# A change to a kernel

A Trainium2 kernel in raw Bass. Each change is traced through the code before it is run; then its result is given, and at the end why.

## The inputs

From the reference program:

~~~python
D_MODEL = 1024
BATCH = 1
SEQ = 512
DEPTH = 2
ATT_WIDTH = D_MODEL // 2
ATT_DIM = 64
ATT_HEADS = ATT_WIDTH // ATT_DIM
ATT_KV_HEADS = 2
KV_WIDTH = ATT_KV_HEADS * ATT_DIM
ROPE_DIM = ATT_DIM // 4
ROPE_THETA = 500000.0
CMP_BLOCK = 32
CMP_STRIDE = 16
SEL_BLOCK = 64
SEL_TOPK = 16
WINDOW = 512
Q_BLOCK = 128
FORCE_BONUS = 1.0e4
M_WIDTH = D_MODEL - ATT_WIDTH
M_HEADS = 4
M_DIM = M_WIDTH // M_HEADS
M_CHUNK = 64
M_CONV = 4
D_FF = ((8 * D_MODEL // 3 + 127) // 128) * 128
FFN_CONV = 3
RMS_EPS = 1e-6
IN_SIZES = (ATT_WIDTH, KV_WIDTH, KV_WIDTH, KV_WIDTH, KV_WIDTH, KV_WIDTH, KV_WIDTH,
            3 * ATT_HEADS, 2 * M_WIDTH, M_WIDTH, 2 * M_HEADS, M_WIDTH)
IN_COLS = sum(IN_SIZES)
kernel_name = 'hybrid_nsa_mlstm_convffn_adaln'
_drawn_inputs = setup_inputs
def setup_inputs(seed: int = 0) -> dict:
    key = jax.random.key(seed)
    ks = jax.random.split(key, 24)
    n = jax.random.normal
    L_ = DEPTH
    x = n(ks[0], (BATCH, SEQ, D_MODEL), jnp.float32)
    c = n(ks[1], (BATCH, D_MODEL), jnp.float32)
    offset = jax.random.randint(ks[2], (BATCH, 1), 0, 4096, dtype=jnp.int32)
    positions = offset + jnp.arange(SEQ, dtype=jnp.int32)[None, :]
    f_bias = jnp.linspace(3.0, 6.0, M_HEADS, dtype=jnp.float32)[None, :] + 0.1 * n(ks[3], (L_, M_HEADS))
    i_bias = 0.1 * n(ks[4], (L_, M_HEADS))
    return {
        'x': x,
        'c': c,
        'positions': positions,
        'norm1_g': 1.0 + 0.05 * n(ks[5], (L_, D_MODEL)),
        'norm2_g': 1.0 + 0.05 * n(ks[6], (L_, D_MODEL)),
        'ada_w': n(ks[7], (L_, D_MODEL, 6 * D_MODEL)) * (0.5 * D_MODEL ** -0.5),
        'ada_b': 0.02 * n(ks[8], (L_, 6 * D_MODEL)),
        'w_in': n(ks[9], (L_, D_MODEL, IN_COLS)) * D_MODEL ** -0.5,
        'cmp_pos': 0.1 * n(ks[10], (L_, 2, CMP_BLOCK, ATT_DIM)),
        'cmp_w1': n(ks[11], (L_, 2, CMP_BLOCK * ATT_DIM, ATT_DIM)) * (CMP_BLOCK * ATT_DIM) ** -0.5,
        'cmp_w2': n(ks[12], (L_, 2, ATT_DIM, ATT_DIM)) * ATT_DIM ** -0.5,
        'att_norm_g': 1.0 + 0.05 * n(ks[13], (L_, ATT_WIDTH)),
        'm_conv_w': n(ks[14], (L_, M_CONV, 2 * M_WIDTH)) * M_CONV ** -0.5,
        'm_conv_b': 0.02 * n(ks[15], (L_, 2 * M_WIDTH)),
        'm_gate_b': jnp.concatenate([i_bias, f_bias], axis=-1),
        'm_norm_g': 1.0 + 0.05 * n(ks[16], (L_, M_WIDTH)),
        'w_out': n(ks[17], (L_, D_MODEL, D_MODEL)) * D_MODEL ** -0.5,
        'ffn_up': n(ks[18], (L_, D_MODEL, 2 * D_FF)) * D_MODEL ** -0.5,
        'ffn_conv_w': n(ks[19], (L_, FFN_CONV, D_FF)) * FFN_CONV ** -0.5,
        'ffn_conv_b': 0.02 * n(ks[20], (L_, D_FF)),
        'ffn_down': n(ks[21], (L_, D_FF, D_MODEL)) * D_FF ** -0.5,
        'final_g': 1.0 + 0.05 * n(ks[22], (D_MODEL,)),
    }
def setup_inputs(seed=0):
    import zlib
    import numpy as np
    out = dict(_drawn_inputs(seed))
    spreads = {}
    factors = {'norm2_g': 2.8, 'att_norm_g': 3.295, 'm_conv_b': 8.0, 'm_norm_g': 3.756, 'ffn_conv_b': 8.0}
    for name, (base, spread) in spreads.items():
        noise = np.random.default_rng([zlib.crc32(name.encode()), seed]).standard_normal(out[name].shape)
        drawn = base * np.exp(spread * noise) if base else spread * noise
        out[name] = __import__('jax').numpy.asarray(drawn.astype(out[name].dtype))
    for name, factor in factors.items():
        out[name] = (out[name] * factor).astype(out[name].dtype)
    return out
~~~

## The kernel

This version passes the check below. Parts that the changes do not touch are left out, as marked.

~~~python
from contextlib import ExitStack
import numpy as np
import concourse.bass as bass
from concourse import mybir
dt = mybir.dt
F32, F32R, BF16 = dt.float32, dt.float32r, dt.bfloat16
ALU = mybir.AluOpType
ACT = mybir.ActivationFunctionType
AX = mybir.AxisListType
P = 128
D = 1024
T = 512
# ... lines 13 to 17 left out
NH, DH, NG = 8, 64, 2
R = NH // NG
MH, MD = 4, 128
# ... lines 21 to 31 left out
PARS = [("ada_b", 48), ("norm1_g", KD), ("norm2_g", KD), ("m_conv_w", 4 * KD), ("cmp_pos", CB),
        ("ffn_conv_b", KF), ("m_conv_b", KD), ("ffn_conv_w", 3 * KF), ("att_norm_g", KD // 2),
        ("m_norm_g", KD // 2)]
AB, N1, N2, MW, CP, FB, MB, FW, MG = (sum(n for _, n in PARS[:i]) for i in range(9))
NPAR = sum(n for _, n in PARS)
U_QKV, U_MV, U_MO, U_MQK, U_OUT, U_UP, U_DOWN, UNITS = 0, 6, 8, 10, 14, 18, 40, 52
SLOT = 2048
RAW, HI = 3, 2
AUNITS = 24
ARING = 4
EARLY = 8
DOWN_K = [(0, 8), (8, 15), (15, 22)]
# ... lines 44 to 49 stand in the diff
T_BANK = (4, 5, 7, 6)
NW = NH * TT
BH = 2
NB = NH // BH
BW = BH * TT
W_OFF = [0, 512, 896, 1152]
W_ALL = 1280
NEXT_AT = {20: 0, 21: 1, 22: 2, 23: 3, 24: 4, 26: 5, 28: 6, 30: 7}
def slot_of(u):
    return (u + (u >= U_DOWN)) % RAW
def slot_need(u):
    before = [v for v in range(u) if slot_of(v) == slot_of(u)]
    return before[-1] + 1 if before else max(v for v in range(UNITS) if slot_of(v) == slot_of(u)) - UNITS + 1
def build(nc, x, c, positions, norm1_g, norm2_g, ada_w, ada_b, w_in, cmp_pos, cmp_w1, cmp_w2,
          att_norm_g, m_conv_w, m_conv_b, m_gate_b, m_norm_g, w_out, ffn_up, ffn_conv_w,
          ffn_conv_b, ffn_down, final_g, out):
    ctx = ExitStack()
    with ctx:
        cursor = [16512]
        def place(name, shape, dtype=F32, at=None):
            size = int(np.prod(shape[1:])) * (2 if dtype == BF16 else 4)
            if at is None:
                at = cursor[0]
# ... lines 73 to 79 stand in the diff
        h_lo = place("h_lo", [P, KD, T], F32R)
        raw_at = cursor[0]
        w_raw = place("w_raw", [P, RAW, SLOT])
        w_lo = place("w_lo", [P, RAW, SLOT], F32R, at=raw_at)
        w_hi = place("w_hi", [P, HI, SLOT], F32R)
        sq = place("sq", [P, T])
        diag = place("diag", [P, TT, P], at=cursor[0] - 4 * T)
        hm_at = cursor[0]
        hm = place("hm", [P, 3, T])
# ... lines 89 to 95 stand in the diff
        ones = place("ones", [P, P])
        eps = place("eps", [P, 1])
        ms = place("ms", [P, TT])
        root = place("root", [P, TT])
        tiny = place("tiny", [P, 1])
        par_all = place("par_all", [P, 4, P])
        par = place("par", [P, NPAR])
        cact = place("cact", [P, KD])
        mod = place("mod", [P, 48])
        am = place("am", [P, 2, KD])
        cos = place("cos", [P, TT, 2, HALF])
        sin = place("sin", [P, TT, 2, HALF])
        cmask = place("cmask", [P, TT, NCP])
        gate_b = place("gate_b", [MH, L, 2])
        ada_at = cursor[0]
        a_raw = place("a_raw", [P, 2, SLOT])
        union = cursor[0]
        hid_hi = place("hid_hi", [P, KF, T], F32R)
        hid_lo = place("hid_lo", [P, KF, T], F32R)
        end = cursor[0]
# ... lines 116 to 118 left out
            def place(self, name, shape, dtype=F32):
                size = (int(np.prod(shape[1:])) * 4 + 31) // 32 * 32
                t = place(name, shape, dtype, at=self.at)
                self.at += size
                assert self.at <= self.stop, (name, self.at - self.stop)
                return t
        mix = Region(union, end)
        tok_at = mix.at
        tok = mix.place("tok", [P, NJ, TT, P])
        qk = place("qk", [P, NJ, T], F32R, at=tok_at)
        mw = place("mw", [P, 3, T], at=tok_at)
        mws = place("mws", [P, 2, W_ALL], at=tok_at + 3 * T * 4)
        v_sw = mix.place("v_sw", [P, TT, 2, NG, DH + 1])
        v_m = mix.place("v_m", [P, TT, MH, MD + 1])
        mixt_at = mix.at
        mixt = mix.place("mixt", [P, TT, D])
        a_mix = place("a_mix", [P, 2, SLOT], at=mixt_at)
        a_slot = [a_raw[:, 0, :], a_raw[:, 1, :], a_mix[:, 0, :], a_mix[:, 1, :]]
        mqk_at = mix.at
# ... lines 138 to 144 stand in the diff
        pT = place("pT", [P, TT, 2, P], at=late)
        gif = mix.place("gif", [P, TT, NGATE + 2 * MH])
        asum0 = place("asum0", [P, 2, T], at=mixt_at - 8256)
        a_mqk = place("a_mqk", [P, 2, SLOT], at=mqk_at)
        a_tok = place("a_tok", [P, 2, SLOT], at=tok_at + 16384)
        a_early = a_slot + [a[:, i, :] for a in (a_mqk, a_tok) for i in range(2)]
        xtok = place("xtok", [P, TT, D], at=tok_at)
        otok = place("otok", [P, TT, D], at=mixt_at)
        prow = place("prow", [P, 4, P], at=late)
        pos_i = place("pos_i", [P, TT], dt.int32, at=late + 4096)
        ang = place("ang", [P, TT, HALF], at=late + 4096 + 64)
        angn = place("angn", [P, TT, HALF], at=late + 4096 + 64 + 128)
        posf = place("posf", [P, TT], at=late + 4096 + 64 + 256)
        invf = place("invf", [P, HALF], at=late + 4096 + 64 + 288)
        over = place("over", [P, TT, HALF], at=late + 4096 + 64 + 320)
# ... lines 160 to 166 stand in the diff
        csc = place("csc", [P, TT, NH, NCP], at=hm_at)
        hidk = att.place("hidk", [DH, NG, NCP])
        hidv = att.place("hidv", [DH, NG, 4, NCP])
        kcmp = att.place("kcmp", [P, NG, NCP])
        vcmp = att.place("vcmp", [P, NG, R, DH])
        w2 = att.place("w2", [DH, 2, DH])
        cmx = att.place("cmx", [P, TT, NH])
        csum = att.place("csum", [P, TT, NH])
        nmx = att.place("nmx", [P, NB, TT, BH, 2])
        coef = att.place("coef", [P, 2, TT])
        acol = att.place("acol", [P, 2, TT, MH])
# ... lines 178 to 181 left out
        ffn = Region(ada_at, union)
        fy = ffn.place("fy", [P, 2, T])
        ft = ffn.place("ft", [P, 2, T])
        psum = ctx.enter_context(nc.psum_tensor("psum", [P, 8, T], F32))
# ... lines 186 to 217 left out
        s_qm0, s_qm = sem("s_qm0"), sem("s_qm")
# ... lines 219 to 261 left out
        for i, tile in enumerate(tiles):
            row = 0
            for name, src in tile:
                loads.append((i, row, src))
                where[name] = i * P + row
                row += src.shape[0]
            assert row <= P
            tile_rows.append(row)
# ... lines 270 to 373 left out
        def _(pool):
            g = nc.gpsimd
            g.memset(ident[:], 0.0)
# ... lines 377 to 379 left out
            g.memset(ones[:], 1.0)
# ... lines 381 to 383 left out
            for m in (ident, identb):
# ... lines 385 to 394 left out
            def low(l, u, i=0):
                pool.wait_ge(s_hi, l * UNITS + i * BODY + (u + 1))
                g.tensor_tensor(w_lo[:, slot_of(u), :], w_raw[:, slot_of(u), :],
                                w_hi[:, u % HI, :].bitcast(F32), ALU.subtract).then_inc(s_lo, 1)
            def low_part(l, u, n):
                pool.wait_ge(s_hi, l * UNITS + u + 1)
                g.tensor_tensor(w_lo[:, slot_of(u), 0:n], w_raw[:, slot_of(u), 0:n],
                                w_hi[:, u % HI, 0:n].bitcast(F32), ALU.subtract).then_inc(s_lo, 1)
            def square(first, norm, c8):
                pool.wait_ge(s_xu, first + c8 + 1)
                if c8 == 0:
                    pool.wait_ge(s_ss, norm)
                    g.tensor_tensor(hm[:, 2, :], xT[:, 0, :], xT[:, 0, :], ALU.mult)
                else:
                    g.tensor_tensor(sq[:], xT[:, c8, :], xT[:, c8, :], ALU.mult)
# ... lines 410 to 414 left out
                    pool.drain()
            for c8 in range(KD - 2):
                square(0, 0, c8)
            with pool.Fori(0, L) as l:
                low(l, 0)
                pool.wait_ge(s_ss, 2 * l + 1)
                low(l, 1)
                g.memset(v_sw[:, :, :, :, DH:DH + 1], 1.0)
                g.memset(v_m[:, :, :, MD:MD + 1], 1.0)
                pool.drain().then_inc(s_vone, 1)
                for u in range(2, 16):
                    if u == U_OUT + 1:
                        unit_used(pool, l, U_OUT - 1)
                        for h in range(BH, NH):
                            q = qk[0:DH, h, :].bitcast(F32)
                            g.tensor_tensor(qm[0:DH, h, :], q, ones[0:DH, 0:1].broadcast_to([DH, T]), ALU.mult)\
                                .then_inc(s_qm, 1)
                    if u in (4, 5):
                        low_part(l, u, 4 * 288)
                    else:
                        low(l, u)
                for h in range(NH):
                    pool.wait_ge(s_gated, l * NH + h + 1)
                    o3 = mixt[:, :, h * DH:(h + 1) * DH]
                    for br in range(2):
                        g.tensor_tensor(o3, o3, t12[:, h % 2, br], ALU.add)
                        if br == 0:
                            pool.drain()
                    pool.drain()
                    if h >= 1:
                        pool.wait_ge(s_asq, l * NH + h)
                    g.tensor_tensor(sqb[:], o3, o3, ALU.mult).then_inc(s_comb, 1)
# ... lines 447 to 453 left out
                def hidden_low(l, f, i, idx):
                    pool.wait_ge(s_fhi, l * KF + i * BODY + (f + 1))
                    g.tensor_tensor(hid_lo[:, bass.ds(idx, 1), :], ft[:, f % 2:f % 2 + 1, :],
                                    hid_hi[:, bass.ds(idx, 1), :].bitcast(F32), ALU.subtract)\
# ... lines 458 to 478 left out
        def _(act):
            s = nc.scalar
            act.dma_start(pos_i[:], positions[0].rearrange("(t p) -> p t", p=P),
                          allow_slow_non_contiguous=True).then_inc(s_pos, 16)
            for i, row, src in sorted(loads, key=lambda x: -x[0]):
                act.dma_start(prow[row:row + src.shape[0], i, :], src).then_inc(s_par, 16)
            def rope_tables():
                act.wait_ge(s_ang, 1)
                for i in range(2):
                    s.activation(sin[:, :, i, :], ang[:], ACT.Sin)
                act.wait_ge(s_ang, 2)
                for i in range(2):
# ... lines 491 to 497 stand in the diff
                    if late is not None and i == 0:
                        act.wait_ge(s_ag, late)
                    if i == 0:
                        act.wait_ge(s_ss, norm)
                    s.activation(hm[:, i, :], xT[:, KD - 2 + i, :], ACT.Square).then_inc(s_sql, 1)
                s.activation(tiny[:], eps[:], ACT.Sqrt)
            def high(l, u, i=0, n=SLOT):
                r = slot_of(u)
                before = sum(slot_of(v) == r for v in range(u))
                per = sum(slot_of(v) == r for v in range(UNITS))
                act.wait_ge(s_w[r], l * (32 * per) + i * (32 * BODY // RAW) + 32 * (before + 1))
                act.wait_ge(s_used, l * UNITS + i * BODY + (u - 1 + CREDIT))
                s.activation(w_hi[:, u % HI, 0:n], w_raw[:, r, 0:n], ACT.Copy).then_inc(s_hi, 1)
# ... lines 511 to 529 left out
            for c8 in range(KD):
                act.wait_ge(s_xT, c8 + 1)
                s.activation(xT[:, c8, :], bank[c8 % 6], ACT.Copy).then_inc(s_xu, 1)
            last_squares(0, 0)
            with act.Fori(0, L) as l:
# ... lines 535 to 544 left out
                def high_of(j, scale):
                    act.wait_ge(s_tp, l * NJ + (j - J_K + 4 if j >= J_K else j + 8) + 1)
                    b = T_BANK[(j - J_K + 4 if j >= J_K else j + 8) % 4]
                    s.activation(qk[:, j, :], bank[b], ACT.Copy, scale=scale).then_inc(s_thi, 1)
# ... lines 549 to 553 left out
                for u in range(U_OUT):
# ... lines 555 to 561 left out
                    if u == U_MV + 1:
                        for t in range(TT):
                            projected(act, l, 3, t)
                            s.activation(v_m[:, t, :, 0:MD], bank[t].rearrange("p (h d) -> p h d", h=MH), ACT.Copy)\
                                .then_inc(s_mvev, 1)
                    if u == U_MQK + 3:
                        act.wait_ge(s_col, l + 1)
                        cols = bank[6][:, 0:2 * TT * MH].rearrange("p (i t h) -> p i t h", i=2, t=TT)
                        s.activation(acol[:, 0], cols[:, 0], ACT.Copy)
                        s.activation(acol[:, 1], cols[:, 1], ACT.Exp, scale=-1.0).then_inc(s_acol, 1)
                    if u < U_OUT - 1:
                        high(l, u + 2, n=width(u + 2))
                    if u == 1:
                        for t in range(TT):
                            projected(act, l, 0, t)
                            s.activation(tok[:, 0:NH, t, :].rearrange("p h (s d) -> p h s d", s=2),
                                         bank[t].rearrange("p (h s d) -> p h s d", h=NH, s=1)
                                         .broadcast_to([P, NH, 2, DH]), ACT.Copy).then_inc(s_qev, 1)
                    if u >= U_MQK:
                        unit_used(act, l, u)
                        if u == U_OUT - 1:
                            s.activation(qm[0:DH, 0:BH, :], qk[0:DH, 0:BH, :].bitcast(F32), ACT.Copy)\
                                .then_inc(s_qm0, 1)
                        for c8 in (2 * (u - U_MQK), 2 * (u - U_MQK) + 1):
                            conv_first(c8)
                            if c8 >= MH:
                                s.activation(craw[c8 - MH], bank[c8 % 4], ACT.Copy).then_inc(s_craw, 1)
                    if u == U_MQK:
                        act.wait_ge(s_hid, l + 1)
                        hid_ps = bank[4][0:DH, 0:4 * NCP].rearrange("p (i g n) -> p i g n", i=2, g=NG)
                        s.activation(hidk[:, :, 0:NC], hid_ps[:, 0, :, 0:NC], ACT.Silu)
                        for gr in range(NG):
                            last = s.activation(hidv[:, gr, :, 0:NC],
                                                hid_ps[:, 1, gr:gr + 1, 0:NC].broadcast_to([DH, 4, NC]), ACT.Silu)
                        last.then_inc(s_hids, 1)
                    if u == U_MQK + 1:
                        for c8 in (0, 1):
                            conv_silu(c8)
                        act.wait_ge(s_ib, l + 1)
                        s.activation(fe[:], fe[:], ACT.Exp, scale=-1.0)
                        act.drain()
                        s.activation(fe[:], fe[:], ACT.Ln, bias=ones[0:MH, 0:1]).then_inc(s_ln, 1)
                        for t in range(TT):
                            act.wait_ge(s_csub, l * TT + t + 1)
                            s.activation(csc[:, t], csc[:, t], ACT.Exp).then_inc(s_cexp, 1)
                def max_rows(b):
                    act.wait_ge(s_nr, l * NB + b + 1)
                    s.activation(qm[DH:DH + 2, BH * b:BH * (b + 1), :], psum[DH:DH + 2, 6:6 + BH, :], ACT.Copy)\
                        .then_inc(s_nrow, 1)
                max_rows(0)
                def evacuate(h):
                    act.wait_ge(s_PV, l * NW + TT * h + TT)
                    if h:
                        act.wait_ge(s_oT, l * NH + h)
                    s.activation(ot[:], psum[0:DH + 1, 4:6, :], ACT.Copy).then_inc(s_oev, 1)
                for z in range(NW):
                    if z % TT == 1 and z > TT:
                        evacuate(z // TT - 1)
                    if z % BW == BW - 1 and z < NW - 1:
                        max_rows(z // BW + 1)
                    if z == 2:
# ... lines 623 to 633 left out
                def mixer_high(c8):
                    act.wait_ge(s_mT, l * KD + c8 + 1)
                    s.activation(h_hi[:, c8, :], bank[c8 % 4], ACT.Copy,
# ... lines 637 to 671 left out
                def hidden_step(l, f, i, idx):
# ... lines 673 to 680 left out
                    s.activation(hid_hi[:, bass.ds(idx, 1), :], ft[:, f % 2:f % 2 + 1, :], ACT.Copy)\
# ... lines 682 to 693 left out
            for c8 in range(KD):
                act.wait_ge(s_yT, c8 + 1)
                s.activation(otok[:, :, c8 * P:(c8 + 1) * P],
                             bank[c8 % 4].rearrange("p (t n) -> p t n", t=TT), ACT.Copy).then_inc(s_yev, 1)
        @block.vector
        def _(dve):
# ... lines 700 to 709 left out
            v.tensor_tensor(ang[:], posf[:].unsqueeze(2).broadcast_to([P, TT, HALF]),
                            invf[:].unsqueeze(1).broadcast_to([P, TT, HALF]), ALU.mult)
            dve.drain()
            MAGIC = 12582912.0
            v.tensor_scalar(angn[:], ang[:], float(1 / (2 * np.pi)), MAGIC, ALU.mult, ALU.add)
            dve.drain()
            v.tensor_scalar(angn[:], angn[:], MAGIC, None, ALU.subtract)
            for step in (C1, C2, C3):
                dve.drain()
                v.scalar_tensor_tensor(out=ang[:], in0=angn[:], scalar=-step, in1=ang[:], op0=ALU.mult, op1=ALU.add)
# ... lines 720 to 723 left out
            v.tensor_scalar(over[:], angn[:], PI, -float(2 * np.pi), ALU.is_gt, ALU.mult)
# ... lines 725 to 733 left out
            def rstd(n):
# ... lines 735 to 740 left out
                v.tensor_tensor(diag[:], ident[:].unsqueeze(1).broadcast_to([P, TT, P]),
                                ms[:].unsqueeze(2).broadcast_to([P, TT, P]), ALU.mult).then_inc(s_dg, 1)
                dve.wait_ge(s_rb, n + 1)
            def norm(l, n, chunks, which):
                rstd(n)
                shift = (0, 24)[which]
                for c8 in range(KD + 1):
                    if c8 < KD:
                        if c8 >= 3:
                            dve.wait_ge(s_hlo, chunks + c8 - 2)
                        v.scalar_tensor_tensor(out=hm[:, c8 % 3, :], in0=xT[:, c8, :],
                                               scalar=am[:, which, c8:c8 + 1], in1=bank[7],
                                               op0=ALU.mult, op1=ALU.mult).then_inc(s_hm, 1)
                    if c8 >= 1:
                        b = c8 - 1
                        dve.wait_ge(s_hhi, chunks + b + 1)
                        v.scalar_tensor_tensor(out=h_lo[:, b, :], in0=hm[:, b % 3, :],
                                               scalar=mod[:, shift + b:shift + b + 1],
                                               in1=h_hi[:, b, :].bitcast(F32),
                                               op0=ALU.add, op1=ALU.subtract).then_inc(s_hlo, 1)
            def x_update(l, gate, ada=None):
                for q in range(4):
# ... lines 763 to 766 left out
                    for e in range(2):
                        c8 = 2 * q + e
                        ps = (pair((q + 2) % 3) if gate == 16 else pair((q + 1) % 3))[e]
                        v.scalar_tensor_tensor(out=xT[:, c8, :], in0=ps, scalar=mod[:, gate + c8:gate + c8 + 1],
                                               in1=xT[:, c8, :], op0=ALU.mult, op1=ALU.add).then_inc(s_xu, 1)
            def multiply(j, src, sums):
                cols, dst = src.rearrange("p (k n) -> p k n", k=KD // 2), sums[:, j // 2 % 2, :]
                for kk in range(KD // 2):
                    k = j % 2 * (KD // 2) + kk
                    if k == 0:
                        last = v.tensor_scalar(dst, cols[:, kk, :], cact[:, k:k + 1], None, ALU.mult)
                    else:
                        last = v.scalar_tensor_tensor(out=dst, in0=cols[:, kk, :], scalar=cact[:, k:k + 1], in1=dst,
                                                      op0=ALU.mult, op1=ALU.add)
# ... lines 781 to 803 left out
            with dve.Fori(0, L) as l:
# ... lines 805 to 813 left out
                v.scalar_tensor_tensor(out=am[:, 0, :], in0=mod[:, 8:16], scalar=1.0, in1=par[:, N1:N1 + KD],
                                       op0=ALU.add, op1=ALU.mult)
                dve.drain().then_inc(s_mod, 1)
                norm(l, 2 * l, 2 * KD * l, 0)
                def doubled(j, t, src):
                    return v.tensor_copy(tok[:, j:j + NG, t, :].rearrange("p g (s d) -> p g s d", s=2),
                                         src.rearrange("p (g s d) -> p g s d", g=NG, s=1)
                                         .broadcast_to([P, NG, 2, DH]))
                for j in range(EARLY, 16):
                    ada(l, j)
                for i in range(TT, 3 * TT):
# ... lines 825 to 829 left out
                    ps = bank[i % PB]
                    if group == 1:
                        doubled(J_X, t, ps[:, 0:128])
                        doubled(J_X + 2, t, ps[:, 128:256])
                        doubled(J_K, t, ps[:, 256:384])
                        last = v.tensor_copy(v_sw[:, t, 0, :, 0:DH],
                                             ps[:, 384:512].rearrange("p (g d) -> p g d", g=NG))
                    else:
                        doubled(J_K + 2, t, ps[:, 0:128])
                        v.tensor_copy(v_sw[:, t, 1, :, 0:DH], ps[:, 128:256].rearrange("p (g d) -> p g d", g=NG))
                        last = v.tensor_copy(gif[:, t, :], ps[:, 256:288])
# ... lines 841 to 846 left out
                cosb, sinb = (m[:].rearrange("p t s d -> p (t s) d").unsqueeze(1)
                              .broadcast_to([P, 14, 2 * TT, HALF]) for m in (cos, sin))
                v.tensor_tensor(rt[:, 0], x1, sinb, ALU.mult)
                v.tensor_tensor(rt[:, 1], x2, sinb, ALU.mult)
                dve.drain()
                v.tensor_tensor(x1, x1, cosb, ALU.mult)
                v.tensor_tensor(x2, x2, cosb, ALU.mult)
                dve.drain()
                v.tensor_tensor(x1, x1, rt[:, 1], ALU.subtract)
                v.tensor_tensor(x2, x2, rt[:, 0], ALU.add)
                dve.drain().then_inc(s_rope, 1)
                for j in range(18, AUNITS):
                    ada(l, j)
# ... lines 860 to 865 stand in the diff
                v.scalar_tensor_tensor(out=am[:, 1, :], in0=mod[:, 32:40], scalar=1.0, in1=par[:, N2:N2 + KD],
                                       op0=ALU.add, op1=ALU.mult)
                dve.drain().then_inc(s_mod, 1)
                dve.wait_ge(s_ift, l + 1)
                v.tensor_scalar(ib[:], bank[5][0:MH, :], gate_b[:, bass.ds(l, 1), 0:1].rearrange("h a b -> h (a b)"),
                                None, ALU.add)
                v.tensor_scalar(fb[:], bank[7][0:MH, :], gate_b[:, bass.ds(l, 1), 1:2].rearrange("h a b -> h (a b)"),
                                None, ALU.add)
                dve.drain()
                v.scalar_tensor_tensor(out=fe[:], in0=fb[:], scalar=-1.0, in1=fb[:], op0=ALU.mult, op1=ALU.max)
                dve.drain().then_inc(s_ib, 1)
                for n in range(4):
                    dve.wait_ge(s_tp, l * NJ + n + 1)
                    for half in range(2):
                        p0, p1 = half * DH, (half + 1) * DH
                        src = bank[T_BANK[n]][p0:p1, :].rearrange("p (n c s) -> p n c s", s=2, c=CS // 2)
                        for ab in range(2):
                            col = CP + n // 2 * CS + ab * (CS // 2)
                            last = v.tensor_tensor(
                                xab[p0:p1, n, ab, :].rearrange("p (n c) -> p n c", c=CS // 2), src[:, :, :, half],
                                par[p0:p1, col:col + CS // 2].unsqueeze(1).broadcast_to([DH, NCP, CS // 2]),
                                ALU.add)
                    last.then_inc(s_tev, 1)
                for n in range(4):
                    dve.wait_ge(s_thi, l * (NJ - 4) + n + 1)
# ... lines 891 to 897 stand in the diff
                    low = qk[DH:P, h, :]
                    v.scalar_tensor_tensor(out=low, in0=bank[T_BANK[h % 4]][DH:P, :], scalar=DH ** -0.5,
                                           in1=low.bitcast(F32), op0=ALU.mult, op1=ALU.subtract).then_inc(s_tev, 1)
                def conv_rest(c0):
                    for k in (2, 1, 0):
                        sh = MC - 1 - k
                        for c8 in (c0, c0 + 1):
                            if k == 2 and c0 >= MH:
                                dve.wait_ge(s_craw, l * MH + c8 - MH + 1)
                            elif k == 2:
                                dve.wait_ge(s_cv1, l * 2 * MH + c8 + 1)
                            last = v.scalar_tensor_tensor(
                                out=mqk[:, c8, sh:T], in0=(bank[c8 % 4] if c0 < MH else craw[c8 - MH])[:, 0:T - sh],
                                scalar=par[:, MW + k * KD + c8:MW + k * KD + c8 + 1], in1=mqk[:, c8, sh:T],
                                op0=ALU.mult, op1=ALU.add)
# ... lines 913 to 924 left out
                for t in range(TT):
                    dve.wait_ge(s_cS, l * TT + t + 1)
                    v.tensor_tensor(csc[:, t], bank[4 + t][:, 0:NH * NCP].rearrange("p (h n) -> p h n", h=NH),
                                    cmask[:, t, :].unsqueeze(1).broadcast_to([P, NH, NCP]), ALU.add)
# ... lines 929 to 933 left out
                for t in range(TT):
                    v.tensor_tensor(csc[:, t], csc[:, t], cmx[:, t, :].unsqueeze(2).broadcast_to([P, NH, NCP]),
                                    ALU.subtract).then_inc(s_csub, 1)
                conv_rest(2)
                dve.wait_ge(s_ln, l + 1)
                one = ones[0:MH, 0:1].broadcast_to([MH, T])
                v.scalar_tensor_tensor(out=fb[:], in0=fb[:], scalar=0.0, in1=fe[:], op0=ALU.min, op1=ALU.subtract)
                dve.drain()
                v.tensor_tensor_scan(brow[:], one, fb[:], 0.0, ALU.mult, ALU.add)
                dve.drain()
                v.tensor_tensor(ib[:], ib[:], brow[:], ALU.subtract)
                dve.drain()
# ... lines 946 to 955 stand in the diff
                dve.drain()
                v.tensor_scalar(csum[:], csum[:], TINY, None, ALU.max)
                dve.drain()
                v.reciprocal(csum[:], csum[:])
                dve.drain()
                dve.wait_ge(s_gat, l + 1)
                gates = gat[:].rearrange("p t (h b) -> p t h b", b=3)
                v.tensor_tensor(csum[:], csum[:], gates[:, :, :, 0], ALU.mult)
                dve.drain()
                for i in range(2):
                    dve.wait_ge(s_cT, l * TT + 2 * i + 2)
                    v.tensor_copy(pT[:, 2 * i:2 * i + 2].rearrange("p t g q -> p (t g q)"), bank[4 + i])\
                        .then_inc(s_cTev, 1)
                for t in range(TT):
                    dve.wait_ge(s_cO, l * TT + t + 1)
                    v.tensor_tensor(mixt[:, t, 0:T].rearrange("p (h d) -> p h d", h=NH),
                                    bank[C_BANK[t]].rearrange("p (h d) -> p h d", h=NH),
                                    csum[:, t, :].unsqueeze(2).broadcast_to([P, NH, DH]), ALU.mult)\
                        .then_inc(s_cev, 1)
                def maxima(w):
# ... lines 976 to 978 left out
                    v.tensor_reduce(out=nmx[:, h // BH, t, h % BH, :], in_=psum[:, b:b + 2, 0:n],
# ... lines 980 to 982 left out
                def gated(h):
                    dve.wait_ge(s_oT, l * NH + h + 1)
                    ps = psum[:, 6:8, 0:TT * (DH + 1)].rearrange("p b (t d) -> p b t d", t=TT)
                    v.reciprocal(coef[:], ps[:, :, :, DH])
                    dve.drain()
                    v.tensor_tensor(coef[:], coef[:], gates[:, :, h, 1:3].rearrange("p t b -> p b t"), ALU.mult)
# ... lines 989 to 991 left out
                    v.tensor_tensor(t12[:, h % 2], ps[:, :, :, 0:DH],
                                    coef[:].unsqueeze(3).broadcast_to([P, 2, TT, DH]), ALU.mult)\
# ... lines 994 to 1006 left out
                def mixer_low(c8):
                    dve.wait_ge(s_mhi, l * KD + c8 + 1)
                    v.scalar_tensor_tensor(out=h_lo[:, c8, :], in0=bank[c8 % 4],
                                           scalar=par[:, MG + c8:MG + c8 + 1], in1=h_hi[:, c8, :].bitcast(F32),
                                           op0=ALU.mult, op1=ALU.subtract).then_inc(s_mlo, 1)
                def head_out(h):
                    for e in range(2):
                        dve.wait_ge(s_mO, l * 8 + 2 * h + e + 1)
                        ps = bank[6 + e][:, 0:2 * (MD + 1)].rearrange("p (t d) -> p t d", t=2)
                        v.scalar_tensor_tensor(out=den[:, e, :], in0=ps[:, :, MD], scalar=-1.0,
                                               in1=acol[:, 1, 2 * e:2 * e + 2, h], op0=ALU.mult, op1=ALU.max)
                        dve.drain()
                        v.tensor_tensor(den[:, e, :], ps[:, :, MD], den[:, e, :], ALU.max)
# ... lines 1020 to 1022 left out
                        for i in range(2):
                            t = 2 * e + i
                            last = v.scalar_tensor_tensor(
                                out=mixt[:, t, T + h * MD:T + (h + 1) * MD], in0=ps[:, i, 0:MD],
                                scalar=den[:, e, i:i + 1], in1=mixt[:, t, T + h * MD:T + (h + 1) * MD],
                                op0=ALU.mult, op1=ALU.mult)
                        last.then_inc(s_mev, 1)
                for h in range(MH):
                    for j in range(TT):
# ... lines 1032 to 1035 left out
                        v.scalar_tensor_tensor(out=mws[:, h % 2, W_OFF[j]:W_OFF[j] + n],
                                               in0=pair(z % 3)[0][:, 0:n], scalar=MSCALE, in1=mw[:, z % 3, 0:n],
                                               op0=ALU.mult, op1=ALU.mult).then_inc(s_mWS, 1)
# ... lines 1039 to 1045 left out
                    if h == 1:
# ... lines 1047 to 1049 left out
                        for t in range(TT):
                            o3 = mixt[:, t, 0:T].rearrange("p (h d) -> p h d", h=NH)
                            last = v.tensor_tensor(o3, o3, ssq2[:, t, 0:NH].unsqueeze(2).broadcast_to([P, NH, DH]),
                                                   ALU.mult)
# ... lines 1054 to 1060 left out
                for h in range(MH):
                    o3 = mixt[:, :, T + h * MD:T + (h + 1) * MD]
                    v.tensor_tensor(o3, o3, ssq2[:, :, NH + h:NH + h + 1].broadcast_to([P, TT, MD]), ALU.mult)\
# ... lines 1064 to 1068 left out
                def hidden_step(l, f, i, idx):
# ... lines 1070 to 1072 left out
                    v.scalar_tensor_tensor(out=y[:, 1:T], in0=a_ps[:, 0:T - 1],
                                           scalar=par[:, bass.ds(idx + FW + KF, 1)], in1=y[:, 1:T],
                                           op0=ALU.mult, op1=ALU.add)
                    dve.drain()
                    v.scalar_tensor_tensor(out=y[:, 2:T], in0=a_ps[:, 0:T - 2],
                                           scalar=par[:, bass.ds(idx + FW, 1)], in1=y[:, 2:T],
                                           op0=ALU.mult, op1=ALU.add).then_inc(s_y2, 1)
                    dve.wait_ge(s_z, l * KF + i * BODY + (f + 1))
                    dve.wait_ge(s_flo, l * KF + i * BODY + (f - 1 + CREDIT))
                    v.tensor_tensor(ft[:, f % 2, :], v_ps, y, ALU.mult).then_inc(s_fv, 1)
# ... lines 1083 to 1090 left out
            for c8 in range(KD):
                if c8 >= 3:
                    dve.wait_ge(s_yT, c8 - 2)
                v.scalar_tensor_tensor(out=hm[:, c8 % 3, :], in0=xT[:, c8, :],
                                       scalar=par_all[:, FROW // P, FROW % P + c8:FROW % P + c8 + 1], in1=bank[7],
                                       op0=ALU.mult, op1=ALU.mult).then_inc(s_fin, 1)
        @block.tensor
        def _(pe):
# ... lines 1099 to 1102 left out
            for i in range(4):
                n = tile_rows[i]
                last = nc.tensor.transpose(bank[7][:, i * P:i * P + n], prow[0:n, i, :], ident[0:n, 0:n])
            last.then_inc(s_prT, 1)
            pe.wait_ge(s_x, 16 * TT)
            for c8 in range(KD):
                if c8 >= 6:
                    pe.wait_ge(s_xu, c8 - 5)
                for t in range(TT):
                    last = nc.tensor.transpose(bank[c8 % 6][:, t * P:(t + 1) * P],
                                               xtok[:, t, c8 * P:(c8 + 1) * P], ident[:])
                last.then_inc(s_xT, 1)
            def ada_sums(l, g, src=asum):
                pe.wait_ge(s_asum, l * (AUNITS // 2) + g + 1)
                for i in range(4):
                    at = 4 * (g % (AUNITS // 2)) + i
                    last = m(bank[6][:, at:at + 1], src[:, g % 2, i * P:(i + 1) * P], ones[:, 0:1],
                             start=True, stop=True)
                last.then_inc(s_ag, 1)
            def sum_squares(n):
                pe.wait_ge(s_sqa, n + 1)
                for i, src in enumerate((2, 0, 1)):
                    if i:
                        pe.wait_ge(s_sql, 2 * n + i)
                    for t in range(TT):
                        last = m(bank[7][:, i * TT + t:i * TT + t + 1], hm[:, src, t * P:(t + 1) * P], ones[:, 0:1],
                                 start=True, stop=True)
                last.then_inc(s_ss, 1)
            def spread(n):
                pe.wait_ge(s_dg, n + 1)
                m(bank[7], ones[:], diag[:].rearrange("p t q -> p (t q)"), start=True, stop=True).then_inc(s_rb, 1)
            def three(ps, l_hi, l_lo, r_hi, r_lo, first, last):
                m(ps, l_hi, r_hi, start=first, stop=False)
                m(ps, l_hi, r_lo, start=False, stop=False)
                return m(ps, l_lo, r_hi, start=False, stop=last)
# ... lines 1138 to 1200 left out
            with pe.Fori(0, L) as l:
# ... lines 1202 to 1211 left out
                def transpose_chunk(n):
                    j = (J_X + n, J_K + n - 4, n - 8, n - 8)[n // 4]
# ... lines 1214 to 1221 left out
                    for t in range(TT):
                        last = nc.tensor.transpose(bank[T_BANK[n % 4]][:, t * P:(t + 1) * P], tok[:, j, t, :],
                                                   ident[:])
                    last.then_inc(s_tp, 1)
                def gate_rows():
                    pe.wait_ge(s_pev, l * 2 * TT + 2 * TT)
                    for i, b in enumerate((5, 7)):
                        for t in range(TT):
                            last = nc.tensor.transpose(bank[b][0:MH, t * P:(t + 1) * P],
                                                       gif[:, t, NGATE + i * MH:NGATE + (i + 1) * MH], ident[:])
# ... lines 1232 to 1252 left out
                def compressed_scores(t):
                    if t == 0:
                        pe.wait_ge(s_cmpev, l + 1)
                    for h in range(NH):
                        last = m(bank[4 + t][:, h * NCP:(h + 1) * NCP], qk[:, h, t * P:(t + 1) * P].bitcast(F32),
                                 kcmp[:, h // R, :], start=True, stop=True)
                    last.then_inc(s_cS, 1)
                def compressed_transposes(t):
                    pe.wait_ge(s_cexp, l * TT + TT)
                    for g in range(NG):
                        at = (t % 2) * 256 + g * P
                        last = nc.tensor.transpose(bank[4 + t // 2][:, at:at + P],
                                                   csc[:, t, g * R:(g + 1) * R, :].rearrange("p r n -> p (r n)"),
                                                   ident[:])
# ... lines 1267 to 1273 left out
                def gate_columns():
                    pe.wait_ge(s_rows, l + 1)
                    pe.wait_ge(s_cev, l * TT + 1)
                    for i, rows in enumerate((ib, mrow)):
                        for t in range(TT):
                            last = m(bank[6][:, i * 16 + t * MH:i * 16 + (t + 1) * MH],
                                     rows[:, t * P:(t + 1) * P], ident[0:MH, 0:MH], start=True, stop=True)
                    last.then_inc(s_col, 1)
                def scores(w, after_head=None):
# ... lines 1283 to 1295 left out
                    for br in range(2):
                        ps = bank[b + br]
                        m(ps[:, 0:n], qk[:, h, t * P:(t + 1) * P], qk[:, J_K + 2 * br + h // R, 0:n],
                          start=True, stop=False)
                        last = m(ps[:, t * P:n], identb[:], tri[:], start=False, stop=True)
                    last.then_inc(s_S, 1)
                def max_rows(b):
                    pe.wait_ge(s_nm, l * NW + (b + 1) * BW)
                    for h in range(BH):
                        for t in range(TT):
                            last = m(bank[6 + h][DH:DH + 2, t * P:(t + 1) * P], nmx[:, b, t, h, :], ident[:],
# ... lines 1307 to 1358 left out
                def key_scores(z):
                    h, kb = z // TT, z % TT
                    n, g = (TT - kb) * P, h // R
                    keys = slice(kb * P, (kb + 1) * P)
                    if z == 0:
                        pe.wait_ge(s_craw, l * MH + MH)
                    if z % BW == 0:
                        pe.wait_ge(s_nrow, l * NB + z // BW + 1)
                    if z == 0:
                        pe.wait_ge(s_qm0, l + 1)
                    elif kb == 0 and h >= BH:
                        pe.wait_ge(s_qm, l * (NH - BH) + h - BH + 1)
                    if z >= 2:
                        pe.wait_ge(s_exp, l * NW + z - 1)
                    for br in range(2):
# ... lines 1374 to 1380 stand in the diff
                def values(z):
                    h, kb = z // TT, z % TT
                    pe.wait_ge(s_exp, l * NW + z + 1)
                    if kb == 0:
                        if h == 0:
                            pe.wait_ge(s_nm, l * NW + BW)
                        else:
                            pe.wait_ge(s_oev, l * NH + h)
                    for br in range(2):
                        last = m(bank[4 + br][0:DH + 1, kb * P:T], v_sw[:, kb, br, h // R, :],
                                 pt[:, z % 2, br, 0:(TT - kb) * P], start=(kb == 0), stop=(kb == TT - 1),
                                 skip_group_check=True)
                    last.then_inc(s_PV, 1)
                def outputs(h):
# ... lines 1395 to 1402 left out
                    for br in range(2):
                        for t in range(TT):
                            last = nc.tensor.transpose(bank[6 + br][:, t * (DH + 1):(t + 1) * (DH + 1)],
                                                       ot[:, br, t * P:(t + 1) * P], ident[0:DH + 1, 0:DH + 1])
# ... lines 1407 to 1417 left out
                        scores(w, z // TT - 1 if z > TT and z % TT == 1 else None)
                    if z // BW + 1 < NB and z % BW == TT + 1:
                        pe.wait_ge(s_gated, l * NH + z // TT)
                        max_rows(z // BW + 1)
                    values(z)
                    if z % TT == 0 and z:
                        outputs(z // TT - 1)
                def sources(z):
                    h, j = z // TT, z % TT
                    n = (TT - j) * P
                    if z >= 3:
# ... lines 1429 to 1437 stand in the diff
                    for t in range(TT):
                        e = t // 2
                        if t % 2 == 0:
                            if h >= 1:
                                pe.wait_ge(s_mev, l * 8 + 2 * (h - 1) + e + 1)
                        for j in range(t + 1):
                            at = W_OFF[j] + (t - j) * P
                            last = m(bank[6 + e][:, (t % 2) * (MD + 1):(t % 2 + 1) * (MD + 1)],
                                     mws[:, h % 2, at:at + P], v_m[:, j, h, :], start=(j == 0), stop=(j == t))
                        if t % 2:
                            last.then_inc(s_mO, 1)
# ... lines 1449 to 1458 left out
                def mixed_chunk(c8):
# ... lines 1460 to 1462 left out
                    for t in range(TT):
                        last = nc.tensor.transpose(bank[c8 % 4][:, t * P:(t + 1) * P],
                                                   mixt[:, t, c8 * P:(c8 + 1) * P], ident[:])
# ... lines 1466 to 1518 left out
            for c8 in range(KD):
# ... lines 1520 to 1522 left out
                for t in range(TT):
                    last = nc.tensor.transpose(bank[c8 % 4][:, t * P:(t + 1) * P],
                                               hm[:, c8 % 3, t * P:(t + 1) * P], ident[:])
# ... lines 1526 to 1542 left out
~~~

## The check

Each version is built for the chip and then run in the instruction-level simulator with its race detector on. The run must end, and the outputs must be finite and agree with the reference within bounds. A version can fail by a data race, a semaphore race, a deadlock, NaN or inf, wrong values, a read of memory that it has not written, or a refusal by the build. The simulator fills memory that was never written with NaN and refuses most reads of bytes that still belong to an earlier tile. The race detector takes semaphore waits and drains, with what follows from them, as order. Queue order serves between TensorE's matmuls and transposes, except in the row-tile case below; on another engine it does not order a compute instruction's write after an earlier compute instruction's read, whatever the distance. It also counts as data races, when nothing orders them, two engines on one PSUM bank and 32-partition quadrant, reads included; two matmuls from different row tiles of one tiling mode into one bank and quadrant; and two Pool instructions in which different Q7 cores both read or both write the same 16 partitions, the cores being counted from each operand's start partition. A wait on an engine's compute instruction covers its earlier compute instructions. Most reads of SBUF or PSUM bytes last written under another tensor's name are refused, padding included.

## Change 1, to the kernel above

~~~diff
--- before.py
+++ after.py
@@ -44,6 +44,7 @@
 BODY = 6
 LOOPED = KF // BODY * BODY
 CREDIT = 2
+LOW = 32
 PB = 6
 NJ = 16
 J_K, J_X = 8, 12
@@ -73,7 +74,7 @@
                 cursor[0] += (size + 31) // 32 * 32
             return nc.alloc_sbuf_tensor_at(name, shape, dtype, offset=at)
         xT = place("xT", [P, KD, T])
-        qm = place("qm", [DH + 2, NH, T], F32R, at=cursor[0])
+        qm = place("qm", [P, NH, T], F32R, at=cursor[0])
         h_hi = place("h_hi", [P, KD, T], F32R)
         ot = place("ot", [DH + 1, 2, T], at=cursor[0])
         late_craw = place("late_craw", [P, 2, T], at=cursor[0] + 2 * 4 * T)
@@ -89,7 +90,7 @@
         asum = place("asum", [P, 2, T], at=hm_at)
         craw = [sq[:], hm[:, 2, :], late_craw[:, 0, :], late_craw[:, 1, :]]
         ident = place("ident", [P, P])
-        identr = place("identr", [MH, P], F32R)
+        pick = place("pick", [P, MH], F32R)
         identb = place("identb", [P, P], BF16)
         tri = place("tri", [P, P], BF16)
         triT = place("triT", [P, P], BF16)
@@ -138,7 +139,7 @@
         mqk = mix.place("mqk", [P, 2 * MH, T])
         xab = place("xab", [P, 4, 2, CS // 2 * NCP], at=mqk_at)
         w1 = place("w1", [P, 2, CB // 2, DH], at=mqk_at + 8192)
-        a_hi = mix.place("a_hi", [MH, T], F32R)
+        arow = mix.place("arow", [P, T], F32R)
         late = mix.at
         pt = mix.place("pt", [P, 2, 2, T])
         rt = place("rt", [P, 2, 14, 2 * TT, HALF], at=late)
@@ -160,7 +161,6 @@
         att = Region(ada_at, union)
         ib, fb, fe, brow = (att.place(n, [MH, T]) for n in ("ib", "fb", "fe", "brow"))
         mrow = fe
-        a_lo = place("a_lo", [MH, T], F32R, at=ada_at + 3 * 4 * T)
         t12 = place("t12", [P, 2, 2, TT, DH], at=ada_at)
         sqb = place("sqb", [P, TT, DH], at=ada_at + 4096)
         gat = att.place("gat", [P, TT, NGATE])
@@ -491,7 +491,9 @@
                     last = s.activation(cos[:, :, i, :], angn[:], ACT.Sin)
                 last.then_inc(s_sin, 1)
                 act.wait_ge(s_const, 1)
-                s.activation(identr[:], ident[0:MH, :], ACT.Copy)
+                s.activation(pick[:], ident[:, 0:MH], ACT.Copy)
+                act.drain()
+                s.activation(pick[LOW:LOW + MH, :], ident[LOW:LOW + MH, LOW:LOW + MH], ACT.Copy)
             def last_squares(first, norm, late=None):
                 for i in range(2):
                     act.wait_ge(s_xu, first + KD - 1 + i)
@@ -860,6 +862,7 @@
                 dve.wait_ge(s_ag, l * (AUNITS // 2) + AUNITS // 2)
                 v.tensor_tensor(mod[:, 16:48], bank[6][:, 16:48], par[:, AB + 16:AB + 48], ALU.add)
                 v.memset(hidk[:], 0.0)
+                v.memset(arow[:].bitcast(F32), 0.0)
                 v.memset(hidv[:], 0.0)
                 v.memset(vcmp[:], 0.0)
                 dve.drain()
@@ -891,7 +894,7 @@
                     v.tensor_tensor(qk[0:DH, J_X + n, :], bank[T_BANK[n]][0:DH, :], qk[0:DH, J_K + n, :].bitcast(F32),
                                     ALU.subtract)
                     row = DH + n // NG
-                    v.tensor_copy(qk[DH:DH + 2, J_X + n, :], ident[DH:DH + 2, row:row + 1].broadcast_to([2, T]))\
+                    v.tensor_copy(qk[DH:P, J_X + n, :], ident[DH:P, row:row + 1].broadcast_to([DH, T]))\
                         .then_inc(s_tev, 1)
                 for h in range(NH):
                     dve.wait_ge(s_thi, l * (NJ - 4) + 4 + h + 1)
@@ -946,10 +949,10 @@
                 v.tensor_tensor_scan(fb[:], one, ib[:], -3.0e38, ALU.mult, ALU.max)
                 dve.drain()
                 v.tensor_tensor(mrow[:], brow[:], fb[:], ALU.add)
-                v.tensor_scalar(a_hi[:], fb[:], -1.0, None, ALU.mult)
-                dve.drain()
-                v.scalar_tensor_tensor(out=a_lo[:], in0=fb[:], scalar=-1.0, in1=a_hi[:].bitcast(F32),
-                                       op0=ALU.mult, op1=ALU.subtract)
+                v.tensor_scalar(arow[0:MH, :], fb[:], -1.0, None, ALU.mult)
+                dve.drain()
+                v.scalar_tensor_tensor(out=arow[LOW:LOW + MH, :], in0=fb[:], scalar=-1.0,
+                                       in1=arow[0:MH, :].bitcast(F32), op0=ALU.mult, op1=ALU.subtract)
                 dve.drain().then_inc(s_rows, 1)
                 dve.wait_ge(s_cexp, l * TT + TT)
                 v.tensor_reduce(out=csum[:], in_=csc[:], axis=AX.X, op=ALU.add)
@@ -1374,7 +1377,7 @@
                         ps = bank[2 * (z % 2) + br]
                         q = qk[:, h, kb * P:T]
                         m(ps[:, 0:n], qk[:, J_K + 2 * br + g, keys], q, start=True, stop=False)
-                        m(ps[:, 0:n], qk[0:DH + 2, J_X + 2 * br + g, keys], qm[:, h, kb * P:T],
+                        m(ps[:, 0:n], qk[:, J_X + 2 * br + g, keys], qm[:, h, kb * P:T],
                           start=False, stop=False)
                         last = m(ps[:, 0:P], identb[:], triT[:], start=False, stop=True)
                     last.then_inc(s_ST, 1)
@@ -1429,9 +1432,7 @@
                         pe.wait_ge(s_mWS, l * 16 + z - 2)
                     ps, bc = pair(z % 3)
                     m(ps[:, 0:n], mqk[:, MH + h, j * P:(j + 1) * P], mqk[:, h, j * P:T], start=True, stop=True)
-                    for i, part in enumerate((a_hi, a_lo)):
-                        m(bc[:, 0:n], identr[0:MH, h:h + 1].broadcast_to([MH, P]), part[:, j * P:T],
-                          start=(i == 0), stop=False)
+                    m(bc[:, 0:n], pick[:, h:h + 1].broadcast_to([P, P]), arow[:, j * P:T], start=True, stop=False)
                     m(bc[:, 0:P], identb[:], triT[:], start=False, stop=True).then_inc(s_mS, 1)
                 def head_values(h):
                     pe.wait_ge(s_mWS, l * 16 + 4 * h + 4)
~~~

### Trace

1. The hunks in order.
 - Constant `LOW = 32`.
 - `qm` grows from `[DH + 2, NH, T]` (66 partitions) to `[P, NH, T]`, at the same offset `at=cursor[0]`, which `h_hi` takes next.
 - `identr [MH, P]` becomes `pick [P, MH]`, F32R.
 - `a_hi [MH, T]` becomes `arow [P, T]`, in the `mix` region.
 - `a_lo` goes.
 - ACT fills `pick` with two copies and a drain between them.
 - DVE clears `arow` with a memset in each layer.
 - DVE writes `qk[DH:P, J_X + n, :]` where it wrote `qk[DH:DH + 2, ...]`.
 - The DVE split into high and low parts goes to `arow` rows 0-3 and 32-35.
 - In `key_scores`, the second matmul takes all 128 partitions of `qk[:, J_X + ...]` and `qm[:, h, ...]`.
 - In `sources`, two K=4 matmuls become one K=128 matmul on `pick` and `arow`.

2. Space. `qm` is 8*512*4 = 16384 bytes per partition, unchanged, and is placed by an explicit offset, so the cursor does not move. `arow` takes 2048 bytes, as `a_hi` did. `identr` took 512 bytes and `pick` takes 16, padded to 32, so the cursor after it falls by 480. `a_lo` had an explicit offset and did not grow a region. Space shrinks.

3. Is `pick` right and fully written? `ident[:, 0:MH]` writes all 128 partitions: row p, column h is 1 where p = h < 4. After `act.drain()`, partitions 32-35 receive `ident[32:36, 32:36]`, a 4x4 identity. Column h therefore holds ones at rows h and 32+h and zeros elsewhere. Start partition 32 is a quadrant start for both source and destination. `act.wait_ge(s_const, 1)` stands in front, as it did for `identr`. The drain orders the write after the write. PE's first read is in `sources`, after mask products that depend on much later ACT increments, for instance `s_exp`; a wait on ACT's compute instruction covers its earlier compute instructions. This place holds.

4. Is `arow` written everywhere before it is read? The memset covers [128, 512]. It stands in a block with `dve.drain()` after it, and the row writes come much later. `arow[0:MH, :]` gets -fb. After a drain, `arow[32:36, :]` gets -fb minus `arow[0:4]`. Both SBUF inputs, `fb` and `arow[0:MH]`, start in partition 0, so they share a quadrant, and the Trainium skill's page on the Vector engine names a hazard only where two SBUF inputs start in different ones. `dve.drain().then_inc(s_rows, 1)` follows, and the PE wait on `s_rows` in `gate_columns` is printed. Rows 4-31 and 36-127 are zero, under the name `arow`.

5. Can the memset hit bytes still in use? `arow` follows `mqk` (16384 bytes) and precedes `late`. `a_mqk` is 2*2048*4 = 16384 bytes, `xab` is at most the same, and `w1` starts 8192 in with 2*16*64*4 = 8192, so none goes past `mqk`'s end. The other tenant is the `hid_hi`/`hid_lo` pair of the previous layer's FFN. By the memset, DVE has passed `norm` of the new layer, which rests on `xT` updates that follow the down projection reading `hid`. In layer 0 nothing earlier is there. The previous layer's PE reads of `arow` also precede that FFN. No unordered access appears in the printed lines.

6. The new arithmetic in `sources`. For h = 2, j = 1 the stationary operand is `pick[:, 2:3]` broadcast to [128, 128], the moving operand is `arow[:, 128:512]`, n = 384. Each output is arow[2] + arow[34] = high + low, which equals what the two removed matmuls summed. `start=True` now sits on the sole source matmul and the mask adds with `start=False`. Both operands are F32R. The values agree.

7. The `qk` rows. For n = 0 and 1, row = 64; for n = 2 and 3, row = 65. `ident[DH:P, row:row + 1]` gives 1 at partition 64 or 65 and zero at the other 63. `DH` = 64, so the broadcast to [64, T] matches [64 partitions, 512]. The extra partitions 66-127 of `qk[:, J_X + n]` alias `tok`, whose chunk J_X + n is transposed first (`transpose_chunk` index 0 gives `J_X + n`), and the already present writes to partitions 0-63 of the same chunk need the same order. So the stationary operand has all 128 partitions written under `qk`.

8. The moving operand, `qm[:, h, kb * P:T]`. Question: who writes partitions 66-127 under the name `qm`? The printed writers are:
 - Pool `qm[0:DH, h, :]` for h in 2..7, partitions 0-63.
 - ACT `qm[0:DH, 0:BH, :]`, partitions 0-63, heads 0-1.
 - ACT `max_rows`, `qm[DH:DH + 2, BH * b:BH * (b + 1), :]`, partitions 64-65.
 
 The diff adds no `qm` write. The left-out lines are unchanged, and in the passing version `qm` had only 66 partitions, so none of them could name partition 66 or above. There is no writer of partitions 66-127.

9. What those bytes hold. `qm` and `h_hi` share an offset and 16384 bytes. In layer 0, ACT fills `h_hi` for the first norm (its chunks are read back by `norm` as `h_hi[:, b, :]`), all 128 partitions. At z = 0, h = 0, kb = 0, g = 0, the matmul reads `qm[0:128, 0, 0:512]` after its waits on `s_nrow` and `s_qm0`; partitions 66-127 are still last written under `h_hi`. Numerically the zero rows of `qk` would cancel finite leftovers, so the value would be right. The check nevertheless refuses this read of bytes last written under another tensor's name. Zero weights do not prevent the read.

10. Could something fail earlier? The work before `key_scores` z = 0 that changed is `pick`, the `arow` writes and the `qk` rows, all closed above. `sources` comes after the attention loop. Whether the builder objects to a memset through a float32 view of an F32R tensor is not something the Trainium skill says; the printed code gives no sign of it.

11. Weighing. The `arow`, `pick` and `qk` widenings each come with a write of the additional partitions; the `qm` widening does not. The read in `key_scores` at z = 0 of layer 0 is met on every schedule, and touches 62 partitions of `h_hi` leftovers. The forecast is a refused read of another tensor's data.

Verdict before the run: it reads memory that it has not written, or goes out of bounds (chance of passing: 4 in 100).

### Result

The version read memory that it had not written, or went out of bounds.

~~~text
RuntimeError: Attempt to read data for sbuf tensor qm_50 (id: 7) accessed memory that's potentially conflicting with
  - h_hi_51 (line 75, 
~~~

## Trying a fix

Steps 8 and 9 found this fault: the message's `qm_50` and `h_hi_51` are the overlapping pair, and the widened `qm[:, h, kb * P:T]` set it off. The message is cut after "line 75". The repair must write partitions 66-127 in every layer, before `max_rows` fills 64-65.

~~~diff
--- before.py
+++ after.py
@@ -583,4 +583,7 @@
                         unit_used(act, l, u)
                         if u == U_OUT - 1:
+                            for head in range(NH):
+                                s.activation(qm[DH:P, head, :], ident[DH:P, 0:1].broadcast_to([DH, T]), ACT.Copy)
+                            act.drain()
                             s.activation(qm[0:DH, 0:BH, :], qk[0:DH, 0:BH, :].bitcast(F32), ACT.Copy)\
                                 .then_inc(s_qm0, 1)
~~~

Column 0 of `ident` is zero on partitions 64-127, so eight copies put zeros there under `qm`, after `unit_used` for the last unit reading `h_hi`. The drain orders `max_rows` behind them, and `s_qm0` covers them for PE. No space or count changes. The risk is an `h_hi` reader that `unit_used` does not cover, though existing writes to partitions 0-63 rest on the same wait, or a later fault in `sources`, hidden so far. Chance of passing: 86 in 100.

The patched version passed the check.

The pass confirms that zeros written under `qm`, with the drain before `max_rows`, close the refused read; the patched version was not run on a chip. The patch cures the fault and keeps the 128-partition product, at the price of eight added ACT copies and a drain in each layer. No run tested the drain alone. The zeros have to come before `max_rows` only because the copies also cover partitions 64-65; a write of partitions 66-127 alone would not overlap it. "the last unit reading `h_hi`" is true only before `mixer_high` refills it, and rests on the left-out body of `unit_used`.

## Why change 1 failed

The rule comes from the check: most reads of bytes last written under another tensor's name are refused, and for this matmul a zero weight in the other operand does not excuse the read. Before the change, the second product in `key_scores` was cut to `0:DH + 2`, exactly the partitions that the printed writers filled.

The lines that fill `h_hi` for the norm are left out. If its leftovers are finite, as the passing kernel's finite outputs suggest, they meet zero rows and add nothing.

The trace in hindsight. Step 8 decided it, by listing the three printed writers of `qm` and using the old 66-partition shape to rule out the left-out lines. That inference is slightly too strong, because an open slice such as `qm[:, ...]` in a left-out line would have grown with the tensor, but the message bears out its conclusion. Step 9 holds too: it gave the rule and the first read.

Steps 3, 5 and 10 leaned partly on order in left-out lines. The patched version keeps `pick`, `arow` and the widened `qk` rows, and its pass settles those doubts for the simulator, including the memset through a float32 view that step 10 left open.

To carry over. When a read is widened to more partitions, as in a matmul's contraction, even against zero rows, list who writes the new partitions of each operand under its own name, especially where a tensor shares its offset with another. If a write is added or widened to fill them, check its order against any narrower write that it overlaps.
